# A change to a kernel

A Trainium2 kernel in Tile. Each change is traced through the code before it is run; then its result is given, and at the end why.

## The inputs

From the reference program:

~~~python
D_MODEL = 2048
BATCH = 1
SEQ = 256
DEPTH = 2
CHUNK = 64
N_MIXERS = 2
N_HEADS = 16
HEAD_DIM = D_MODEL // N_HEADS
Q_BLOCK = 128
SGU_CHUNK = 128
SGU_WIDTH = D_MODEL
SGU_GROUPS = 16
SGU_GROUP_DIM = SGU_WIDTH // SGU_GROUPS
D_FF = 4 * D_MODEL
N_FOX = (DEPTH + 1) // 2
N_SGU = DEPTH // 2
EPS = 1e-6
NEG_INF = -1e30
kernel_name = "fox_gmlp_interleaved_hybrid"
_drawn_inputs = setup_inputs
def setup_inputs(seed: int = 0) -> dict:
    key = jax.random.key(seed)
    ks = jax.random.split(key, 20)
    f32 = jnp.float32
    d_in = D_MODEL ** -0.5
    x = jax.random.normal(ks[0], (BATCH, SEQ, D_MODEL), f32)
    g_mix = 1.0 + 0.05 * jax.random.normal(ks[1], (DEPTH, D_MODEL), f32)
    g_mlp = 1.0 + 0.05 * jax.random.normal(ks[2], (DEPTH, D_MODEL), f32)
    fox_w_in = d_in * jax.random.normal(ks[3], (N_FOX, D_MODEL, 3 * D_MODEL + N_HEADS), f32)
    fox_b_f = jnp.linspace(2.0, 6.0, N_HEADS, dtype=f32)[None, :] + 0.1 * jax.random.normal(ks[4], (N_FOX, N_HEADS), f32)
    fox_g_q = 1.0 + 0.05 * jax.random.normal(ks[5], (N_FOX, HEAD_DIM), f32)
    fox_g_k = 1.0 + 0.05 * jax.random.normal(ks[6], (N_FOX, HEAD_DIM), f32)
    fox_w_out = d_in * jax.random.normal(ks[7], (N_FOX, D_MODEL, D_MODEL), f32)
    sgu_w_in = d_in * jax.random.normal(ks[8], (N_SGU, D_MODEL, 2 * SGU_WIDTH), f32)
    sgu_b_in = 0.02 * jax.random.normal(ks[9], (N_SGU, 2 * SGU_WIDTH), f32)
    sgu_g_v = 1.0 + 0.05 * jax.random.normal(ks[10], (N_SGU, SGU_GROUPS, SGU_GROUP_DIM), f32)
    sgu_w_s = 0.5 * SGU_CHUNK ** -0.5 * jax.random.normal(ks[11], (N_SGU, SGU_GROUPS, SGU_CHUNK, SGU_CHUNK), f32)
    sgu_b_s = 1.0 + 0.1 * jax.random.normal(ks[12], (N_SGU, SGU_GROUPS, SGU_CHUNK), f32)
    sgu_w_out = SGU_WIDTH ** -0.5 * jax.random.normal(ks[13], (N_SGU, SGU_WIDTH, D_MODEL), f32)
    mlp_w1 = d_in * jax.random.normal(ks[14], (DEPTH, D_MODEL, D_FF), f32)
    mlp_w2 = 0.5 * D_FF ** -0.5 * jax.random.normal(ks[15], (DEPTH, D_FF, D_MODEL), f32)
    return {"x": x, "g_mix": g_mix, "g_mlp": g_mlp,
            "fox_w_in": fox_w_in, "fox_b_f": fox_b_f, "fox_g_q": fox_g_q, "fox_g_k": fox_g_k, "fox_w_out": fox_w_out,
            "sgu_w_in": sgu_w_in, "sgu_b_in": sgu_b_in, "sgu_g_v": sgu_g_v, "sgu_w_s": sgu_w_s, "sgu_b_s": sgu_b_s, "sgu_w_out": sgu_w_out,
            "mlp_w1": mlp_w1, "mlp_w2": mlp_w2}
def setup_inputs(seed=0):
    import zlib
    import numpy as np
    out = dict(_drawn_inputs(seed))
    spreads = {}
    factors = {'fox_g_q': 3.941, 'fox_g_k': 4.481, 'sgu_b_in': 5.017, 'sgu_g_v': 6.966}
    for name, (base, spread) in spreads.items():
        noise = np.random.default_rng([zlib.crc32(name.encode()), seed]).standard_normal(out[name].shape)
        drawn = base * np.exp(spread * noise) if base else spread * noise
        out[name] = __import__('jax').numpy.asarray(drawn.astype(out[name].dtype))
    for name, factor in factors.items():
        out[name] = (out[name] * factor).astype(out[name].dtype)
    return out
~~~

## The kernel

This version passes the check below. Parts that the changes do not touch are left out, as marked.

~~~python
from contextlib import ExitStack
from itertools import chain, islice
import concourse.bass as bass
import concourse.tile as tile
from concourse import mybir
from concourse.masks import make_identity
F32 = mybir.dt.float32
F32R = mybir.dt.float32r
AF = mybir.ActivationFunctionType
ALU = mybir.AluOpType
AX = mybir.AxisListType
P = 128
D = 2048
S = 256
NT = S // P
KB = D // P
HEADS = 16
HD = D // HEADS
DFF = 4 * D
NSL = 512
GH = 4
EPS = 1e-6
NEG_INF = -1e30
C_GMIX0, C_GMLP0, C_GMIX1, C_GMLP1 = 0, 16, 32, 48
C_GQ, C_GK, C_GV, C_BU, C_BF = 64, 65, 66, 82, 98
N_PAR = 114
HALF = 1024
STAGE_BUFS = 4
SPLIT_BUFS = 4
SPLIT_AHEAD = 3
LOAD_AHEAD = SPLIT_AHEAD + STAGE_BUFS - 1
MC = 8
class Build:
# ... lines 34 to 40 stand in the diff
        self.split = {}
        self.staged = {}
    def load(self, i):
        if i >= len(self.halves) or i in self.staged or callable(self.halves[i]):
            return
        st = self.p_stage.tile([P, HALF], F32, name="w_stage")
        self.staged[i] = st
        src = self.halves[i]
        for sl in self.pieces(i):
            self.nc.sync.dma_start(out=st[:, sl], in_=src[:, sl])
    def sum_up(self, i):
        for fn in self.sums.get(i, ()):
            fn()
    def split_hi(self, i):
# ... lines 55 to 58 left out
        hi = self.p_split.tile([P, HALF], F32R, name="w_hi", bufs=SPLIT_BUFS + 1)
        self.split[i] = [hi, None]
        for sl in self.pieces(i):
            self.nc.scalar.copy(out=hi[:, sl], in_=self.staged[i][:, sl])
    def split_lo(self, i):
        if i >= len(self.halves):
            return
        st, hi = self.staged[i], self.split[i][0]
        lo = self.split[i][1] = self.p_split.tile([P, HALF], F32R, name="w_lo")
        for sl in self.pieces(i):
            self.nc.vector.tensor_tensor(out=lo[:, sl], in0=st[:, sl], in1=hi[:, sl].bitcast(F32), op=ALU.subtract)
    def pieces(self, i):
        n = 2 if i < 2 else 1
        w = HALF // n
# ... lines 73 to 103 stand in the diff
        nc = self.nc
        hi, lo = self.split[i]
        o = getattr(self, opnd)
        ws = slice((kb % 8) * P, (kb % 8 + 1) * P)
        nc.tensor.matmul(out=acc, lhsT=hi[:, ws], rhs=o[:, kb, :, :].rearrange("p a s -> p (a s)"),
                         start=(kb == 0), stop=False)
        nc.tensor.matmul(out=acc[:, 0:S], lhsT=lo[:, ws], rhs=o[:, kb, 0, :], start=False, stop=(kb == KB - 1))
    def chunk_w(self, src, opnd, done):
        i = len(self.halves)
        self.halves += [src[:, 0:HALF], src[:, HALF:]]
        acc = []
        for h in range(2):
            def work(h=h):
                if not acc:
# ... lines 118 to 131 stand in the diff
        r = self.small.tile([P, n], F32, name=name)
        nc.vector.tensor_scalar(out=v, in0=ss, scalar1=inv, scalar2=EPS, op0=ALU.mult, op1=ALU.add)
        nc.gpsimd.tensor_tensor(out=r, in0=v, in1=self.mhalf[:, 0:n], op=ALU.pow)
        return r
    def square_sum(self, ss, t, n):
        junk = self.tmp.tile([P, 2, S], F32, name="m_a").rearrange("p a s -> p (a s)")
        self.nc.scalar.activation(out=junk, in_=self.x[:, t, n * NSL:(n + 1) * NSL], func=AF.Square,
                                  accum_out=ss[:, t, n:n + 1])
    def total_rsqrt(self, ss, key):
        tot = self.small.tile([P, NT], F32, name="tot_" + key)
        self.nc.vector.tensor_reduce(out=tot, in_=ss, axis=AX.X, op=ALU.add)
        self.r[key] = self.rsqrt(tot, NT, 1.0 / D, "r_" + key)
# ... lines 144 to 146 left out
    def put_scaled(self, src, gcol, kb):
        nc = self.nc
        g = self.par[:, gcol + kb:gcol + kb + 1]
        hi, lo = self.H[:, kb, 0, :], self.H[:, kb, 1, :]
        nc.scalar.activation(out=hi, in_=src, func=AF.Copy, scale=g)
        nc.vector.scalar_tensor_tensor(out=lo, in0=src, scalar=g, in1=hi.bitcast(F32), op0=ALU.mult, op1=ALU.subtract)
# ... lines 153 to 156 left out
    def residual(self, n, acc, scale, out=False):
        nc = self.nc
        for t in range(NT):
            w = NSL // 2 if out and n == 3 else NSL
            for a in range(0, NSL, w):
                c0 = n * NSL + a
                xs, part = self.x[:, t, c0:c0 + w], acc[t][:, a:a + w]
# ... lines 164 to 168 left out
                if out:
                    nc.sync.dma_start(out=self.out[t * P:(t + 1) * P, c0:c0 + w], in_=xs)
    def next_norm(self, n, step, gcol, key):
        nc = self.nc
        if n == 0:
            self.ss[key] = self.small.tile([P, NT, 4], F32, name="ss_" + key)
        for t in range(NT):
            self.square_sum(self.ss[key], t, n)
        def transposes():
            for i in range(2):
                ps = self.aux()
# ... lines 180 to 184 left out
                for j in range(2):
                    self.put_scaled(ps[:, j * S:(j + 1) * S], gcol, 4 * n + 2 * i + j)
            if n == 3:
                self.total_rsqrt(self.ss[key], key)
        return transposes
# ... lines 190 to 198 stand in the diff
                if u == 0:
                    last[g, w] = self.unit_x(src, "H", lambda acc, step, done=done: self.at(
                        step + 3, lambda: done(acc, step + 3)))
                else:
                    last[g, w] = self.unit_x(src, "H", done)
            s = last[g, 1] + (8 if g == 0 else 5)
            self.at(last[g, 1] + 3, self.fox_mask)
            self.at(s, lambda g=g: self.fox_scores(g, 0))
            self.at(s + 1, lambda g=g: self.fox_scores(g, 1))
            self.at(s + 1, lambda g=g: self.fox_softmax(g))
            self.at(s + 5, lambda g=g: self.fox_pT(g, 0))
# ... lines 210 to 220 stand in the diff
        nc = self.nc
        ss = self.small.tile([P, NT, 4], F32, name="ss_mix0")
        for t in range(NT):
            nc.sync.dma_start(out=self.x[:, t, :], in_=self.ins["x"][:, t * D:(t + 1) * D])
# ... lines 225 to 229 left out
        self.at(8, stats)
    def fox_f(self):
        nc = self.nc
# ... lines 233 to 239 stand in the diff
            self.put_parts(wf, f[:, :, 0, :], f[:, :, 1, :])
            i = self.ident[0:2 * HEADS, :]
            nc.vector.tensor_tensor(out=sel, in0=i[:, 0:HEADS], in1=i[:, HEADS:2 * HEADS], op=ALU.add)
        def products():
            ps = self.aux()
            for kb in range(KB):
                nc.tensor.matmul(out=ps[0:2 * HEADS, :], lhsT=f[:, kb, :, :].rearrange("p a h -> p (a h)"),
                                 rhs=self.H[:, kb, :, :].rearrange("p a s -> p (a s)"),
                                 start=(kb == 0), stop=(kb == KB - 1))
            nc.scalar.copy(out=z, in_=ps[0:2 * HEADS, :])
        def by_token():
            ps = self.zf = self.aux()
            for t in range(NT):
                for a in range(2):
                    nc.tensor.matmul(out=ps[:, t * HEADS:(t + 1) * HEADS], lhsT=z[:, a * S + t * P:a * S + (t + 1) * P],
                                     rhs=sel, start=(a == 0), stop=(a == 1))
        self.at(self.now + 4, parts)
        self.at(self.now + 6, products)
        self.at(self.now + 8, by_token)
    def fox_f_gate(self):
        nc = self.nc
        n = NT * HEADS
        T = lambda name: self.small.tile([P, n], F32, name=name)
# ... lines 263 to 278 left out
    def fox_c(self):
# ... lines 280 to 286 left out
        self.c = self.small.tile([P, NT * HEADS], F32, name="c_tok")
        nc.vector.tensor_copy(out=self.c, in_=ps[:, 0:NT * HEADS])
        pt = self.aux()
        nc.tensor.matmul(out=pt[0:HEADS, 0:S], lhsT=l0, rhs=self.UO, start=True, stop=False)
        nc.tensor.matmul(out=pt[0:HEADS, P:S], lhsT=l1, rhs=U, start=False, stop=True)
        nct = self.att.tile([P, GH, P], F32, name="tt0").rearrange("p h s -> p (h s)")[0:HEADS, 0:S]
        nc.vector.tensor_scalar(out=nct, in0=pt[0:HEADS, 0:S], scalar1=-1.0, scalar2=None, op0=ALU.mult)
        nc.gpsimd.dma_start(out=self.c_dram, in_=nct)
    def fox_bias(self, g):
        nc = self.nc
        self.cb = self.att.tile([P, GH, S], F32, name="cb")
        rows = self.c_dram[g * GH:(g + 1) * GH, :].rearrange("h s -> (h s)").unsqueeze(0)
        nc.gpsimd.dma_start(out=self.cb.rearrange("p h s -> p (h s)"), in_=rows.broadcast_to([P, GH * S]))
    def fox_mask(self):
        nc, cb = self.nc, self.cb
        t0 = self.t0 = self.att.tile([P, GH, P], F32, name="tt0")
        tri = self.tri.unsqueeze(1).broadcast_to([P, GH, P])
        nc.gpsimd.tensor_tensor(out=t0, in0=cb[:, :, 0:P], in1=tri, op=ALU.add)
        nc.gpsimd.tensor_tensor(out=cb[:, :, P:S], in0=cb[:, :, P:S], in1=tri, op=ALU.add)
    def fox_qk(self, g, w, acc, step):
        nc = self.nc
# ... lines 308 to 314 stand in the diff
        nc.vector.tensor_tensor(out=sq, in0=q, in1=q, op=ALU.mult)
        ss = self.small.tile([P, NT * GH], F32, name="ss_qk")
        nc.vector.tensor_reduce(out=ss, in_=sq, axis=AX.X, op=ALU.add)
        r = self.rsqrt(ss, NT * GH, 1.0 / HD, "r_qk")
        qT = self.att.tile([P, GH, S], F32, name=nm + "T")
        setattr(self, nm + "T", qT)
        def norm():
            nc.vector.tensor_tensor(out=sq, in0=q, in1=r.unsqueeze(2).broadcast_to([P, NT * GH, HD]), op=ALU.mult)
        def transposes():
            for hp in range(2):
                ps = self.aux()
                for j in range(2):
                    for t in range(NT):
                        nc.tensor.transpose(out=ps[:, j * S + t * P:j * S + (t + 1) * P],
                                            in_=sq[:, t * GH + 2 * hp + j, :], identity=self.ident)
# ... lines 330 to 344 left out
    def fox_scores(self, g, hp):
        nc = self.nc
        if hp == 0:
            self.s = self.att.tile([P, GH, S + P], F32, name="scores")
        p0, p1 = self.aux(), self.aux()
# ... lines 350 to 363 left out
    def fox_softmax(self, g):
# ... lines 365 to 374 left out
        def norm():
            nc.vector.reciprocal(out=rden, in_=den)
            for t, sl in enumerate(parts):
                w = sl.stop - sl.start
                nc.vector.tensor_tensor(out=s[:, :, sl], in0=s[:, :, sl],
                                        in1=rden[:, t, :].unsqueeze(2).broadcast_to([P, GH, w]), op=ALU.mult)
        self.at(self.now + 2, norm)
    def fox_pT(self, g, hp):
        nc = self.nc
        if hp == 0:
            self.pT = self.att.tile([P, GH, S + P], F32, name="probsT")
        for h in (2 * hp, 2 * hp + 1):
            ps = self.aux()
# ... lines 388 to 391 left out
    def fox_av(self, g, hp):
        nc = self.nc
        ps = self.aux()
        for j in range(2):
            h = 2 * hp + j
            nc.tensor.matmul(out=ps[:, j * S:(j + 1) * S], lhsT=self.v[:, 0, h * HD:(h + 1) * HD],
                             rhs=self.pT[:, h, 0:S], start=True, stop=False)
            nc.tensor.matmul(out=ps[:, j * S + P:(j + 1) * S], lhsT=self.v[:, 1, h * HD:(h + 1) * HD],
                             rhs=self.pT[:, h, S:S + P], start=False, stop=True)
# ... lines 401 to 413 stand in the diff
        acc = []
        index = {}
        def run(parts, new):
            for c, h in new:
                index[c, h] = len(self.halves)
                self.halves.append(srcs[c][:, h * HALF:(h + 1) * HALF])
            def work():
                if not acc:
                    if late:
                        acc.extend(self.acc()[:, 0:S] for _ in range(2))
                    else:
                        bank = self.acc()
                        acc.extend((bank[:, 0:S], bank[:, S:2 * S], bank))
                for c, a, b in parts:
                    for kb in range(a, b):
                        hi, lo = self.split[index[c, kb // 8]]
                        ws = slice((kb % 8) * P, (kb % 8 + 1) * P)
                        xh, xl = self.H[:, kb, 0, :], self.H[:, kb, 1, :]
# ... lines 432 to 438 stand in the diff
            run([(0, 8, 12), (1, 0, 4)], [(0, 1)])
            yield
            run([(1, 4, 12)], [(1, 0)])
            yield
            run([(0, 12, 16), (1, 12, 16)], [(1, 1)])
        else:
            for c in range(2):
                for h in range(2):
# ... lines 447 to 453 stand in the diff
        rb2 = self.rb.unsqueeze(1).broadcast_to([P, 2, S])
        def done(acc):
            a = self.tmp.tile([P, 2, S], F32, name="m_a")
            if len(acc) == 3:
                nc.vector.scalar_tensor_tensor(out=a, in0=acc[2].rearrange("p (b s) -> p b s", s=S), scalar=0.0, in1=rb2,
                                               op0=ALU.max, op1=ALU.mult)
            else:
                for j in range(2):
                    nc.vector.scalar_tensor_tensor(out=a[:, j, :], in0=acc[j], scalar=0.0, in1=self.rb,
                                                   op0=ALU.max, op1=ALU.mult)
            nc.scalar.activation(out=a, in_=a, func=AF.Square)
            o = self.A[:, 8 * (c % 2):8 * (c % 2) + 8, :, :].rearrange("p (q k) a s -> p q k a s", q=2)[:, :, p, :, :]
            nc.scalar.copy(out=o[:, :, 0, :], in_=a)
            self.at(self.now + 1, lambda: self.quarters(c, p, a, o))
        return done
# ... lines 469 to 481 stand in the diff
    def token_r(self, key):
        nc = self.nc
        r = self.r[key]
        dg = self.tmp.tile([P, 2, S], F32, name="m_a")[:, 0, :]
        for t in range(NT):
            nc.vector.tensor_scalar(out=dg[:, t * P:(t + 1) * P], in0=self.ident, scalar1=r[:, t:t + 1], scalar2=None,
                                    op0=ALU.mult)
# ... lines 489 to 515 stand in the diff
                ("p6", "Q", 1, "b22", summed(1), ((1, n0, ALU.add),)),
                ("p7", "R", 0, "b11", summed(2), ((1, n1, ALU.subtract),)),
                ("p5", "Q", 2, "b12", summed(0), ((0, n1, ALU.subtract), (1, n1, ALU.subtract))),
# ... lines 519 to 567 stand in the diff
            acc = []
            for q in range(2):
                for h in range(2):
                    i = len(self.halves)
                    self.halves.append(self.w2_quad(l, c, n, q)[:, h * HALF:(h + 1) * HALF])
                    def work(i=i, q=q, h=h, acc=acc, n=n):
                        if not acc:
                            acc.extend(self.acc() for _ in range(NT))
                        hi, lo = self.split[i]
                        order = [(k, t) for k in range(2) for t in range(NT)]
                        for k, t in order:
                            b = 8 * (c % 2) + 4 * q + 2 * h + k
                            xh, xl = (self.A[:, b, a, t * P:(t + 1) * P] for a in range(2))
                            ws = slice(k * NSL, (k + 1) * NSL)
# ... lines 582 to 593 stand in the diff
                    yield
    def first(self, l, c):
        for p in range(4):
            b = (l * MC + c) * 8 + p
            yield from self.pair_w3([self.ins["w1"][b], self.ins["w1"][b + 4]], self.relu2(c, p), late=c == p == 0)
    @staticmethod
    def merge(a, na, b, nb):
        i = j = 0
        while i < na or j < nb:
            if j >= nb or (i < na and i * nb <= j * na):
                next(a)
                i += 1
            else:
                next(b)
                j += 1
# ... lines 609 to 616 stand in the diff
            self.SC = self.sp.tile([P, 2, 4, 4, 2, P], F32R, name="SC")
        self.at(s0, begin)
        self.at(s0 + 3, lambda: self.token_r(key))
        def ended(n, step):
            self.at(step + 2, self.next_norm(n, step, gcol, nkey))
        for _ in self.first(l, 0):
# ... lines 623 to 640 stand in the diff
                        lambda acc, step, n=n: self.sgu_v(n, acc, step))
        self.at(s0 + 14, lambda: self.token_r("mix1"))
        for kb in range(16):
            self.chunk_w(ins["sgu_u"][kb], "H", lambda acc, step, kb=kb: self.sgu_u(kb, acc, step))
        self.out_proj("sgu_out", C_GMLP1, "mlp1")
    def sgu_load(self):
        nc = self.nc
        self.end_mix()
        self.sg = self.mix()
        self.wsT = self.sg.tile([P, 16, P], F32, name="wsT")
        nc.sync.dma_start(out=self.wsT, in_=self.ins["sgu_ws"])
        self.mixT = self.sg.tile([P, 16, S], F32, name="mixT")
        self.at(self.now + 5, lambda: nc.vector.tensor_tensor(
            out=self.wsT, in0=self.wsT, in1=self.UO[:, 0:P].unsqueeze(1).broadcast_to([P, 16, P]), op=ALU.mult))
    def sgu_v(self, n, acc, step):
        nc = self.nc
        r = self.r["mix1"]
        bv = self.sg.tile([P, NSL], F32, name="bv")
        bs = self.sg.tile([P, 4, P], F32, name="bs")
        nc.scalar.dma_start(out=bv, in_=self.ins["sgu_bv"][n])
        nc.scalar.dma_start(out=bs, in_=self.ins["sgu_bs"][n])
        v = self.sg.tile([P, NT, 4, HD], F32, name="v_sg")
        sq = self.sg.tile([P, NT, 4, HD], F32, name="v_sq")
# ... lines 664 to 677 left out
        def mix():
            for gp in range(2):
                ps = self.aux()
                for j in range(2):
                    g = 2 * gp + j
                    for t in range(NT):
                        nc.tensor.matmul(out=ps[:, j * S + t * P:j * S + (t + 1) * P], lhsT=sq[:, t, g, :],
                                         rhs=self.wsT[:, 4 * n + g, :], start=True, stop=True)
                for j in range(2):
                    g = 2 * gp + j
                    gv = self.par[:, C_GV + 4 * n + g:C_GV + 4 * n + g + 1]
                    nc.vector.scalar_tensor_tensor(
                        out=self.mixT[:, 4 * n + g, :].rearrange("p (t s) -> p t s", t=NT),
                        in0=ps[:, j * S:(j + 1) * S].rearrange("p (t s) -> p t s", t=NT), scalar=gv,
                        in1=bs[:, g, :].unsqueeze(1).broadcast_to([P, NT, P]), op0=ALU.mult, op1=ALU.add)
# ... lines 693 to 695 left out
    def sgu_u(self, kb, acc, step):
        nc = self.nc
        part = self.tmp.tile([P, 2, S], F32, name="m_a")[:, 0, :]
        a = self.sg.tile([P, S], F32, name="u_a", bufs=3)
        nc.scalar.copy(out=part, in_=acc[:, S:2 * S])
        nc.vector.tensor_tensor(out=a, in0=acc[:, 0:S], in1=part, op=ALU.add)
        nc.vector.tensor_tensor(out=a, in0=a, in1=self.rb, op=ALU.mult)
        def gelu():
            nc.scalar.activation(out=a, in_=a, func=AF.Gelu_apprx_tanh, bias=self.par[:, C_BU + kb:C_BU + kb + 1])
        def gate():
            nc.vector.tensor_tensor(out=a, in0=a, in1=self.mixT[:, kb, :], op=ALU.mult)
        def parts():
            self.put_parts(a, self.A[:, kb, 0, :], self.A[:, kb, 1, :])
        self.at(step + 1, gelu)
        self.at(step + 2, gate)
        self.at(step + 3, parts)
    def run(self):
        tc, nc, ins = self.tc, self.nc, self.ins
        with ExitStack() as ctx:
            pool = lambda name, bufs, **kw: ctx.enter_context(tc.tile_pool(name=name, bufs=bufs, **kw))
            const = pool("const", 1)
            self.p_stage = pool("stage", STAGE_BUFS)
            self.p_split = pool("split", SPLIT_BUFS)
            self.small = pool("small", 1)
# ... lines 720 to 731 stand in the diff
            self.par = const.tile([P, N_PAR], F32, name="par")
            self.c_dram = dram.tile([HEADS, S], F32, name="c_dram")
            self.ident = const.tile([P, P], F32, name="ident")
            self.tri = const.tile([P, P], F32, name="tri")
            self.UO = const.tile([P, 2 * P], F32, name="UO")
            self.mhalf = const.tile([P, 8], F32, name="mhalf")
# ... lines 738 to 744 stand in the diff
            staged = [i for i, src in enumerate(self.halves) if not callable(src)]
            self.loads = {}
            for m, i in enumerate(staged):
                if m >= LOAD_AHEAD:
                    self.loads.setdefault(staged[m - STAGE_BUFS] - SPLIT_AHEAD + 1, []).append(i)
            with tc.manual_schedule():
                nc.scalar.dma_start(out=self.par, in_=ins["par"])
                nc.vector.memset(self.UO, 1.0)
                nc.vector.memset(self.mhalf, -0.5)
                xT = self.xT = self.p_a.tile([P, 2 * KB * S], F32, name="A")
                for i in range(KB // 2):
                    sl = slice(2 * i * S, 2 * (i + 1) * S)
                    nc.sync.dma_start(out=xT[:, sl], in_=ins["xT"][:, sl])
                    if i < STAGE_BUFS:
                        self.load(i)
                nc.scalar.copy(out=self.gq, in_=self.mhalf[:, 0:1])
                warm = self.aux()
# ... lines 762 to 769 left out
                for i in range(STAGE_BUFS, LOAD_AHEAD):
                    self.load(i)
                for i in range(SPLIT_AHEAD):
                    self.h_init(i)
                    self.split_hi(i)
                    self.split_lo(i)
# ... lines 776 to 784 stand in the diff
                        self.load(j)
                    if i + SPLIT_AHEAD < KB // 2:
                        self.h_init(i + SPLIT_AHEAD)
# ... lines 788 to 798 stand in the diff
    return v.reshape(n * 4, P, 4 * NSL)
def _w_chunks(w):
    n = w.shape[1] // P
    return w.reshape(KB, P, n, P).transpose(2, 1, 0, 3).reshape(n, P, KB * P)
def _lay_out(i):
    import numpy as np
    cols = lambda a: np.reshape(a, (-1, P)).T
    wi = i["fox_w_in"][0]
    qkv = wi[:, :3 * D].reshape(D, 3, 4, NSL).transpose(0, 2, 1, 3).reshape(D, 3 * D)
    sw, sb = i["sgu_w_in"][0], i["sgu_b_in"][0]
    par = [cols(i["g_mix"][0]), cols(i["g_mlp"][0]), cols(i["g_mix"][1]), cols(i["g_mlp"][1]),
           cols(i["fox_g_q"][0]), cols(i["fox_g_k"][0]), cols(i["sgu_g_v"][0]), cols(sb[:D]),
           np.broadcast_to(i["fox_b_f"][0], (P, HEADS))]
    x = i["x"][0]
    a = {
        "x": x.reshape(NT, P, D).transpose(1, 0, 2).reshape(P, NT * D),
        "xT": x.T.reshape(KB, P, S).transpose(1, 0, 2).reshape(P, KB * S),
        "par": np.concatenate(par, axis=1),
        "fox_in": _x_chunks(qkv),
        "fox_f": wi[:, 3 * D:].reshape(KB, P, HEADS).transpose(1, 0, 2).reshape(P, KB * HEADS),
        "fox_out": _x_chunks(i["fox_w_out"][0]),
# ... lines 820 to 829 left out
def kernel(**inputs):
# ... lines 831 to 835 left out
    arrays, ins = {}, {}
    for name, a in laid.items():
        arrays[f"in_{name}"] = a
        ins[name] = nc.dram_tensor(f"in_{name}", a.shape, mybir.dt.from_np(a.dtype), kind="ExternalInput").ap()
# ... lines 840 to 844 left out
~~~

## The check

Each version is built for the chip and then run in the instruction-level simulator with its race detector on. The run must end, and the outputs must be finite and agree with the reference within bounds. A version can fail by a data race, a semaphore race, a deadlock, NaN or inf, wrong values, a read of memory that it has not written, or a refusal by the build. The simulator fills memory that was never written with NaN and refuses most reads of bytes that still belong to an earlier tile. Tile gives a tile its slot at its first write; tiles of one tag take their slots in the order in which the code first writes them, while other ready work may be reordered; a deadlock over slots is found when the kernel is built.

## Change 1, to the kernel above

~~~diff
--- before.py
+++ after.py
@@ -34,7 +34,10 @@
     def __init__(self, tc, ins, out):
         self.tc, self.nc, self.ins, self.out = tc, tc.nc, ins, out
         self.halves = []
-        self.steps = []
+        self.seq = []
+        self.steps = 0
+        self.side = None
+        self.behind = {}
         self.sums = {}
         self.quads = {}
         self.tasks = {}
@@ -73,31 +76,46 @@
         return [slice(j * w, (j + 1) * w) for j in range(n)]
     def at(self, step, fn):
         self.tasks.setdefault(step, []).append(fn)
-    def unit_x(self, chunks, opnd, done, by_token=False):
+    def add(self, work, main=True):
+        self.seq.append((main, work))
+        if main:
+            self.steps += 1
+            if self.side:
+                self.side()
+    def beside(self, steps, start, count, end):
+        given = [0]
+        def side():
+            want = count * (self.steps - start) // (end - start)
+            while given[0] < min(want, count):
+                given[0] += 1
+                next(steps)
+        self.side = side
+    def no_side(self, steps):
+        self.side = None
+        assert next(steps, None) is None
+    def unit_x(self, chunks, opnd, done, k_first=0):
         nc = self.nc
         acc = []
         for c, src in enumerate(chunks):
             for h in range(2):
                 i = len(self.halves)
                 self.halves.append(src[:, h * HALF:(h + 1) * HALF])
-                def work(i=i, k0=c * 4 + h * 2):
+                def work(i=i, k0=k_first + c * 4 + h * 2):
                     if not acc:
                         acc.extend(self.acc() for _ in range(NT))
                     hi, lo = self.split[i]
                     o = getattr(self, opnd)
                     order = [(k, t) for k in range(2) for t in range(NT)]
-                    if by_token and k0 == KB - 2:
-                        order.sort(key=lambda kt: kt[1])
                     for k, t in order:
                         kb = k0 + k
                         ws = slice(k * NSL, (k + 1) * NSL)
                         xh = o[:, kb, 0, t * P:(t + 1) * P]
                         xl = o[:, kb, 1, t * P:(t + 1) * P]
-                        nc.tensor.matmul(out=acc[t], lhsT=xh, rhs=hi[:, ws], start=(kb == 0), stop=False)
+                        nc.tensor.matmul(out=acc[t], lhsT=xh, rhs=hi[:, ws], start=(kb == k_first), stop=False)
                         nc.tensor.matmul(out=acc[t], lhsT=xh, rhs=lo[:, ws], start=False, stop=False)
                         nc.tensor.matmul(out=acc[t], lhsT=xl, rhs=hi[:, ws], start=False, stop=(kb == KB - 1))
-                self.steps.append(work)
-        last = len(self.steps) - 1
+                self.add(work)
+        last = self.steps - 1
         self.at(last, lambda: done(acc, last))
         return last
     def mm_w(self, i, acc, kb, opnd):
@@ -118,14 +136,16 @@
                     acc.append(self.acc())
                 for kb in range(8 * h, 8 * h + 8):
                     self.mm_w(i + h, acc[0], kb, opnd)
-            self.steps.append(work)
-        last = len(self.steps) - 1
+            self.add(work)
+        last = self.steps - 1
         self.at(last, lambda: done(acc[0], last))
         return last
     def acc(self):
         return self.p_acc.tile([P, NSL], F32, name="acc")
     def aux(self):
         return self.p_aux.tile([P, NSL], F32, name="aux")
+    def sum_bank(self, name):
+        return self.p_sum.tile([P, NSL], F32, name=name)
     def rsqrt(self, ss, n, inv, name):
         nc = self.nc
         v = self.small.tile([P, n], F32, name=name + "_v")
@@ -190,9 +210,14 @@
     def fox(self):
         nc, ins = self.nc, self.ins
         last = {}
+        side = self.fox_out_first()
         for g in range(4):
             for w in range(3):
                 u = g * 3 + w
+                if u == 7:
+                    for p in range(4):
+                        self.at(self.steps - 3 + 2 * p, lambda p=p: self.fox_sums(p))
+                    self.beside(side, self.steps + 5, 28, 12 * KB // 2 - 3)
                 src = [ins["fox_in"][u * 4 + c] for c in range(4)]
                 done = (lambda acc, step, g=g, w=w: self.fox_qk(g, w, acc, step)) if w < 2 else (
                     lambda acc, step, g=g: self.fox_v(g, acc, step))
@@ -210,11 +235,31 @@
             self.at(s + 6, lambda g=g: self.fox_pT(g, 1))
             self.at(s + 7, lambda g=g: self.fox_av(g, 0))
             self.at(s + 8, lambda g=g: self.fox_av(g, 1))
+        self.no_side(side)
         self.at(2, self.x_norm)
         self.at(9, self.alloc_a)
         self.at(3, self.fox_f)
         self.at(12, self.fox_f_gate)
         self.at(14, self.fox_c)
+    def fox_sums(self, p):
+        if p == 0:
+            self.SC = self.att.tile([P, 4, 4, 2, P], F32R, name="SC")
+        o = self.A[:, p:p + 5:4, :, :]
+        a = self.tmp.tile([P, 2, S], F32, name="m_a")
+        self.nc.vector.tensor_tensor(out=a, in0=o[:, :, 0, :].bitcast(F32), in1=o[:, :, 1, :].bitcast(F32), op=ALU.add)
+        s = self.tmp.tile([P, 2, S], F32, name="m_a").rearrange("p a (t s) -> p (a t) s", t=NT)
+        self.quarter_sums(a, s, self.SC[:, p, :, :, :])
+    def fox_out_first(self):
+        free = {}
+        w = self.ins["fox_out"]
+        for n in range(4):
+            def src(b, n=n):
+                q, h = int(b[1]) - 1, int(b[2]) - 1
+                return w[n * 4 + q].rearrange("p (k c) -> p k c", k=4)[:, :, h * S:(h + 1) * S]
+            yield from self.sum_unit(src, lambda q, t: (lambda k: tuple(
+                self.A[:, 4 * q + k, a, t * P:(t + 1) * P] for a in range(2))), lambda m: (lambda k: tuple(
+                    self.SC[:, k, m, a, :] for a in range(2))), (n * NSL, n * NSL + S), S, free,
+                lambda name: self.sum_bank("Q" if name == "Q" else "R"), main=False)
     def alloc_a(self):
         self.A = self.p_a.tile([P, KB, 2, S], F32R, name="A")
     def x_norm(self):
@@ -233,7 +278,7 @@
         wf = self.att.tile([P, GH, S + P], F32, name="scores").rearrange("p h s -> p (h s)")
         wf = wf[:, 0:KB * HEADS].rearrange("p (k h) -> p k h", h=HEADS)
         nc.sync.dma_start(out=wf, in_=self.ins["fox_f"].rearrange("p (k h) -> p k h", h=HEADS))
-        f = self.att.tile([P, KB, 2, HEADS], F32R, name="f_parts")
+        f = self.att.tile([P, KB, 2, HEADS], F32R, name="tt0")
         sel = self.small.tile([2 * HEADS, HEADS], F32, name="sel")
         z = self.att.tile([P, GH, S + P], F32, name="probsT").rearrange("p h s -> p (h s)")[0:2 * HEADS, 0:2 * S]
         def parts():
@@ -308,7 +353,8 @@
         r0 = self.r["mix0"]
         nm = "qk"[w]
         q = self.att.tile([P, NT * GH, HD], F32, name="qk_nat")
-        sq = self.att.tile([P, NT * GH, HD], F32, name="qk_sq")
+        sq = self.att.tile([P, GH, S + P], F32, name="scores").rearrange("p h s -> p (h s)")
+        sq = sq[:, 0:NT * GH * HD].rearrange("p (n d) -> p n d", d=HD)
         for t in range(NT):
             nc.scalar.activation(out=q[:, t * GH:(t + 1) * GH, :].rearrange("p h d -> p (h d)"), in_=acc[t],
                                  func=AF.Copy, scale=r0[:, t:t + 1])
@@ -401,13 +447,13 @@
         kb = g * GH + 2 * hp
         src = ps.rearrange("p (h s) -> p h s", s=S)
         self.put_parts(src, self.A[:, kb:kb + 2, 0, :], self.A[:, kb:kb + 2, 1, :])
-    def out_proj(self, name, gcol, key):
+    def out_proj(self, name, gcol, key, first=0):
         for n in range(4):
             def done(acc, step, n=n):
                 self.residual(n, acc, None)
                 tr = self.next_norm(n, step, gcol, key)
                 self.at(step + (2 if n < 3 else 1), tr)
-            self.unit_x([self.ins[name][n * 4 + c] for c in range(4)], "A", done)
+            self.unit_x([self.ins[name][n * 4 + c] for c in range(first, 4)], "A", done, first * 4)
     def pair_w3(self, srcs, done, late=False):
         nc = self.nc
         i = len(self.halves)
@@ -432,7 +478,7 @@
                         nc.tensor.matmul(out=acc[c], lhsT=hi[:, ws], rhs=xh, start=(kb == 0), stop=False)
                         nc.tensor.matmul(out=acc[c], lhsT=hi[:, ws], rhs=xl, start=False, stop=False)
                         nc.tensor.matmul(out=acc[c], lhsT=lo[:, ws], rhs=xh, start=False, stop=(kb == KB - 1))
-            self.steps.append(work)
+            self.add(work)
         if late:
             run([(0, 0, 8)], [(0, 0)])
             yield
@@ -447,7 +493,7 @@
                     run([(c, 8 * h, 8 * h + 8)], [(c, h)])
                     if (c, h) != (1, 1):
                         yield
-        self.at(len(self.steps) - 1, lambda: done(acc))
+        self.at(self.steps - 1, lambda: done(acc))
         yield
     def relu2(self, c, p):
         nc = self.nc
@@ -469,13 +515,14 @@
     def quarters(self, c, p, a, o):
         nc = self.nc
         nc.vector.tensor_tensor(out=o[:, :, 1, :], in0=a, in1=o[:, :, 0, :].bitcast(F32), op=ALU.subtract)
-        s = self.sp.tile([P, 4, P], F32, name="sums")
+        self.quarter_sums(a, self.sp.tile([P, 4, P], F32, name="sums"), self.SC[:, c % 2, p, :, :, :])
+    def quarter_sums(self, a, s, d):
+        nc = self.nc
         a11, a21, a12, a22 = a[:, 0, 0:P], a[:, 0, P:S], a[:, 1, 0:P], a[:, 1, P:S]
         nc.vector.tensor_tensor(out=s[:, 0], in0=a22, in1=a21, op=ALU.subtract)
         nc.vector.scalar_tensor_tensor(out=s[:, 1], in0=s[:, 0], scalar=-1.0, in1=a11, op0=ALU.mult, op1=ALU.subtract)
         nc.vector.tensor_tensor(out=s[:, 2], in0=a11, in1=a21, op=ALU.subtract)
         nc.vector.tensor_tensor(out=s[:, 3], in0=a12, in1=s[:, 1], op=ALU.add)
-        d = self.SC[:, c % 2, p, :, :, :]
         nc.scalar.copy(out=d[:, :, 0, :], in_=s)
         self.at(self.now + 1, lambda: nc.vector.tensor_tensor(out=d[:, :, 1, :], in0=s, in1=d[:, :, 0, :].bitcast(F32),
                                                               op=ALU.subtract))
@@ -489,27 +536,28 @@
         ps = self.aux()
         nc.tensor.matmul(out=ps[:, 0:S], lhsT=self.UO[:, P:2 * P], rhs=dg, start=True, stop=True)
         nc.scalar.copy(out=self.rb, in_=ps[:, 0:S])
-    def add_x(self, t, n, bank, op=ALU.add, out=False):
-        for a in range(0, NSL, NSL // 2 if out == 2 else NSL):
-            w = NSL // 2 if out == 2 else NSL
-            xs = self.x[:, t, n * NSL + a:n * NSL + a + w]
+    def add_x(self, t, col, width, bank, op=ALU.add, out=0):
+        w = width // max(out, 1)
+        for a in range(0, width, w):
+            xs = self.x[:, t, col + a:col + a + w]
             self.nc.vector.tensor_tensor(out=xs, in0=xs, in1=bank[:, a:a + w], op=op)
             if out:
-                self.nc.sync.dma_start(out=self.out[t * P:(t + 1) * P, n * NSL + a:n * NSL + a + w], in_=xs)
+                self.nc.sync.dma_start(out=self.out[t * P:(t + 1) * P, col + a:col + a + w], in_=xs)
     def w2_quad(self, l, c, n, q):
         return self.ins["w2"][((l * MC + c) // 2 * 4 + n) * 4 + c % 2 * 2 + q]
-    def sum_unit(self, l, c, u, out):
-        nc = self.nc
-        n0, n1 = 2 * u, 2 * u + 1
+    def mlp_unit(self, l, c, u, out):
+        return self.sum_unit(
+            lambda b: self.w2_quad(l, c, 2 * u + int(b[2]) - 1, int(b[1]) - 1),
+            lambda q, t: (lambda k: tuple(self.A[:, 8 * (c % 2) + 4 * q + k, a, t * P:(t + 1) * P] for a in range(2))),
+            lambda m: (lambda k: tuple(self.SC[:, c % 2, k, m, a, :] for a in range(2))),
+            (2 * u * NSL, (2 * u + 1) * NSL), NSL, self.free,
+            lambda name: self.sum_bank(name) if name in "QR" else self.acc(), out=out)
+    def sum_unit(self, src, blk, summed, cols, width, free, new_bank, out=False, main=True):
+        nc = self.nc
+        n0, n1 = cols
         bank, quad = {}, {}
         first, last = {}, {}
-        def blk(q, t):
-            def get(k):
-                b = 8 * (c % 2) + 4 * q + k
-                return self.A[:, b, 0, t * P:(t + 1) * P], self.A[:, b, 1, t * P:(t + 1) * P]
-            return get
-        def summed(n):
-            return lambda k: (self.SC[:, c % 2, k, n, 0, :], self.SC[:, c % 2, k, n, 1, :])
+        nk = HALF // width
         plan = (("p1", "Q", 0, "b11", blk(0, 0), ((0, n0, ALU.add),)),
                 ("p3", "C12", 0, "b22", summed(3), ((0, n1, ALU.add),)),
                 ("p2", "C11", 0, "b21", blk(1, 0), ((0, n0, ALU.add),)),
@@ -519,49 +567,52 @@
                 ("p4", "R", 1, "b21", blk(1, 1), ((1, n0, ALU.add),)))
         ends = {(0, n0, "C11"): 1, (0, n1, "Q"): 1, (1, n0, "R"): 2, (1, n1, "Q"): 1}
         for name, bname, before, b, x, adds in plan:
-            for j in range(2):
+            for j in range(4 // nk):
                 i = len(self.halves)
                 self.halves.append(lambda b=b, j=j: quad[b][:, j * HALF:(j + 1) * HALF])
                 def work(i=i, j=j, bname=bname, before=before, x=x):
                     if bname not in bank:
-                        bank[bname] = self.aux() if bname in "QR" else self.acc()
+                        bank[bname] = new_bank(bname)[:, 0:width]
                     hi, lo = self.split[i]
-                    for k in range(2):
-                        xh, xl = x(2 * j + k)
-                        ws = slice(k * NSL, (k + 1) * NSL)
+                    for k in range(nk * j, nk * j + nk):
+                        xh, xl = x(k)
+                        ws = slice((k - nk * j) * width, (k - nk * j + 1) * width)
                         for m, (s, w) in enumerate(((xh, hi), (xh, lo), (xl, hi))):
-                            nc.tensor.matmul(out=bank[bname], lhsT=s, rhs=w[:, ws], start=(before == j == k == m == 0),
-                                             stop=(j == k == 1 and m == 2), skip_group_check=True)
-                self.steps.append(work)
-                step = len(self.steps) - 1
+                            nc.tensor.matmul(out=bank[bname], lhsT=s, rhs=w[:, ws], start=(before == k == m == 0),
+                                             stop=(k == 3 and m == 2), skip_group_check=True)
+                step = len(self.seq)
                 first.setdefault(name, step)
                 last[name] = step
-                if j == 1:
+                if j == 4 // nk - 1:
                     for t, n, op in adds:
-                        self.at(step + 1, lambda t=t, n=n, op=op, bname=bname: self.add_x(
-                            t, n, bank[bname], op, out and ends.get((t, n, bname), 0)))
+                        self.behind.setdefault(step + 1, []).append(lambda t=t, n=n, op=op, bname=bname: self.add_x(
+                            t, n, width, bank[bname], op, out and ends.get((t, n, bname), 0)))
+                self.add(work, main)
                 yield
-        def load(b, n, q):
-            t = quad[b] = self.sp.tile([P, 2 * HALF], F32, name=b)
-            nc.sync.dma_start(out=t, in_=self.w2_quad(l, c, n, q))
+        def tile_of(b):
+            return quad[b].rearrange("p (k c) -> p k c", k=4) if len(src(b).shape) == 3 else quad[b]
+        def load(b):
+            quad[b] = self.sp.tile([P, 4 * width], F32, name=b)
+            nc.sync.dma_start(out=tile_of(b), in_=src(b))
         ahead = dict(b11=9, b22=9, b21=9, b12=13)
-        for b, n, q, use, free in (("b11", n0, 0, "p1", "p7"), ("b22", n1, 1, "p3", "p6"), ("b21", n0, 1, "p2", "p4"),
-                                   ("b12", n1, 0, "p2", "p5")):
-            step = max(first[use] - SPLIT_AHEAD - ahead[b], self.free.get(b, 0), 0)
-            self.quads.setdefault(step, []).append(lambda b=b, n=n, q=q: load(b, n, q))
-            self.free[b] = last[free] - SPLIT_AHEAD + 1
+        for b, use, end in (("b11", "p1", "p7"), ("b22", "p3", "p6"), ("b21", "p2", "p4"), ("b12", "p2", "p5")):
+            step = max(first[use] - SPLIT_AHEAD - ahead[b], free.get(b, 0), 0)
+            self.quads.setdefault(step, []).append(lambda b=b: load(b))
+            free[b] = last[end] - SPLIT_AHEAD + 1
             if b == "b12":
                 self.quads.setdefault(step + 3, []).append(lambda: nc.gpsimd.dma_start(
-                    out=quad["b12"], in_=self.w2_quad(l, c, n0, 0), accum_op=ALU.add))
+                    out=tile_of("b12"), in_=src("b11"), accum_op=ALU.add))
         def sums(o, x, y, op):
             return lambda: nc.vector.tensor_tensor(out=quad[o], in0=quad[x], in1=quad[y], op=op)
         def dma_sum(o, x):
             return lambda: nc.gpsimd.dma_start(out=quad[o], in_=quad[x], accum_op=ALU.add)
-        t2 = first["p6"] - 1
+        t2 = max(first["p6"] - 1, last["p3"] + 1)
+        t4 = max(t2 + 2, last["p2"] + 1)
+        t3 = max(t2, first["p7"] - 1)
+        assert t2 <= first["p6"] and t3 <= first["p7"] and t4 < first["p4"]
         self.sums.setdefault(t2, []).append(sums("b22", "b22", "b12", ALU.add))
-        self.sums.setdefault(first["p7"] - 1, []).append(sums("b11", "b22", "b11", ALU.subtract))
-        self.sums.setdefault(t2 + 2, []).append(dma_sum("b21", "b22"))
-        assert t2 > last["p3"] and t2 + 1 > last["p2"] and first["p7"] - 1 > last["p1"]
+        self.sums.setdefault(t3, []).append(sums("b11", "b22", "b11", ALU.subtract))
+        self.sums.setdefault(t4, []).append(dma_sum("b21", "b22"))
     def plain_unit(self, l, c, u, out, ended):
         nc = self.nc
         for n in (2 * u, 2 * u + 1):
@@ -582,12 +633,12 @@
                             for m, (s, w) in enumerate(((xh, hi), (xh, lo), (xl, hi))):
                                 nc.tensor.matmul(out=acc[t], lhsT=s, rhs=w[:, ws], start=(q == h == k == m == 0),
                                                  stop=(q == h == k == 1 and m == 2))
-                    self.steps.append(work)
+                    self.add(work)
                     if (q, h) == (1, 1):
-                        step = len(self.steps) - 1
+                        step = self.steps - 1
                         def done(acc=acc, n=n, step=step):
                             for t in range(NT):
-                                self.add_x(t, n, acc[t], out=out)
+                                self.add_x(t, n * NSL, NSL, acc[t], out=int(out))
                             if ended:
                                 ended(n, step)
                         self.at(step, done)
@@ -609,8 +660,8 @@
         for g in (a, b):
             assert next(g, None) is None
     def mlp(self, l, key, gcol, nkey):
-        s0 = len(self.steps)
-        self.free = dict.fromkeys(("b11", "b12", "b21", "b22"), s0 + 1)
+        s0 = self.steps
+        self.free = dict.fromkeys(("b11", "b12", "b21", "b22"), len(self.seq) + 1)
         def begin():
             self.end_mix()
             self.sp = self.mix()
@@ -623,18 +674,18 @@
             pass
         for c in range(MC):
             if c < MC - 1:
-                second = chain(self.sum_unit(l, c, 0, False), self.sum_unit(l, c, 1, False))
+                second = chain(self.mlp_unit(l, c, 0, False), self.mlp_unit(l, c, 1, False))
                 self.merge(self.first(l, c + 1), 16, second, 28)
                 continue
             out = nkey is None
-            self.merge(self.plain_unit(l, c, 0, out, None if out else ended), 8, self.sum_unit(l, c, 1, out), 14)
+            self.merge(self.plain_unit(l, c, 0, out, None if out else ended), 8, self.mlp_unit(l, c, 1, out), 14)
             if not out:
-                e = len(self.steps) - 1
+                e = self.steps - 1
                 for n in range(2, 4):
                     self.at(e - 1 + n, lambda n=n, e=e: self.at(e + 1 + n, self.next_norm(n, 0, gcol, nkey)))
     def sgu(self):
         nc, ins = self.nc, self.ins
-        s0 = len(self.steps)
+        s0 = self.steps
         self.at(s0 + 1, self.sgu_load)
         for n in range(4):
             self.unit_x([ins["sgu_v"][n * 4 + c] for c in range(4)], "H",
@@ -720,12 +771,13 @@
             self.tmp = pool("tmp", 2)
             dram = pool("dram", 1, space=bass.MemoryType.DRAM)
             self.p_acc = pool("acc", 4, space=bass.MemoryType.PSUM)
-            self.p_aux = pool("aux", 4, space=bass.MemoryType.PSUM)
+            self.p_aux = pool("aux", 2, space=bass.MemoryType.PSUM)
+            self.p_sum = pool("sum", 1, space=bass.MemoryType.PSUM)
             self.p_a = pool("a", 1)
             mix = ctx.enter_context(ExitStack())
             self.mix = lambda: mix.enter_context(tc.tile_pool(name="mix", bufs=1))
             self.end_mix = mix.close
-            self.att = self.mix()
+            self.att = self.sp = self.mix()
             self.ss, self.r = {}, {}
             self.H = const.tile([P, KB, 2, S], F32R, name="H")
             self.x = const.tile([P, NT, D], F32, name="x_res")
@@ -738,7 +790,7 @@
             self.gq = const.tile([P, 1], F32, name="gq")
             self.rb = const.tile([P, S], F32, name="rb")
             self.fox()
-            self.out_proj("fox_out", C_GMLP0, "mlp0")
+            self.out_proj("fox_out", C_GMLP0, "mlp0", 2)
             self.mlp(0, "mlp0", C_GMIX1, "mix1")
             self.sgu()
             self.mlp(1, "mlp1", None, None)
@@ -776,9 +828,10 @@
                 nc.vector.tensor_scalar(out=self.gq, in0=self.par[:, C_GQ:C_GQ + 1], scalar1=float(HD) ** -0.5,
                                         scalar2=None, op0=ALU.mult)
                 self.split_hi(SPLIT_AHEAD)
-                i = 0
-                while i < len(self.steps) or any(s >= i for s in self.tasks):
-                    self.now = i
+                now = -1
+                for i, (main, work) in enumerate(self.seq):
+                    now += main
+                    self.now = now
                     for fn in self.quads.get(i, ()):
                         fn()
                     for j in self.loads.get(i, ()):
@@ -788,11 +841,16 @@
                     self.split_lo(i + SPLIT_AHEAD)
                     self.sum_up(i + SPLIT_AHEAD + 1)
                     self.split_hi(i + SPLIT_AHEAD + 1)
-                    if i < len(self.steps):
-                        self.steps[i]()
-                    for fn in self.tasks.get(i, ()):
+                    work()
+                    for fn in chain(self.behind.get(i, ()), self.tasks.get(now, ()) if main else ()):
                         fn()
-                    i += 1
+                for fn in self.behind.get(len(self.seq), ()):
+                    fn()
+                while any(s > now for s in self.tasks):
+                    now += 1
+                    self.now = now
+                    for fn in self.tasks.get(now, ()):
+                        fn()
 def _x_chunks(w):
     n = w.shape[1] // NSL
     v = w.reshape(4, 4, P, n, NSL).transpose(3, 0, 2, 1, 4)
~~~

### Trace

1. The hunks in order.
 - `__init__`: `steps` becomes a counter of main steps. `seq` holds all work, and `behind` is keyed by seq index.
 - `add`, `beside`, `no_side`: they interleave side work. `unit_x` gains `k_first`.
 - `chunk_w`: uses `add`. `sum_bank`: PSUM tags "Q" and "R" of the new pool "sum".
 - `fox`: `fox_sums` tasks and a side generator from u == 7.
 - `fox_sums`, `fox_out_first`: fill `SC` and run the seven-product scheme over A blocks 0..7.
 - `fox_f`: `f` takes tag "tt0". `fox_qk`: `sq` takes tag "scores".
 - `out_proj`: `first`; `pair_w3`: `add`.
 - `quarter_sums` is split out; `add_x` takes a column and a width.
 - `sum_unit` is made generic; the t2/t3/t4 sums are recomputed.
 - `plain_unit`, `mlp`, `sgu`: counters only.
 - `run`: aux 4 to 2 banks, the sum pool, `sp` = `att`, `out_proj(..., 2)`, and a loop over `seq`.

2. Do halves and seq stay aligned? `unit_x` appends one half and then calls `self.add(work)`, which appends to seq before `self.side()` appends its own half and work. So `split[i]` belongs to seq[i]. `chunk_w` appends two halves at once, but only in `sgu`, after `no_side` has cleared `side`.

3. Side positions. At u == 7 `self.steps` is 56, so start = 61, end = 12*16/2-3 = 93, count 28. `want` = 28*(steps-61)//32: steps 62 gives 0, 63 gives 1, 69 gives 7, 70 still 7, 93 gives 28. Hence there is one main step between any two side steps, and two between units. Unit 1 has p1, p3, p2, p6, p7, p5, p4 at seq 63, 65, 67, 69, 71, 73, 75; unit 2 begins at 78. `no_side` resumes the generator after its 28th yield and it ends, so the assert holds.

4. Does C11 wait for C12 in the single "R" bank? Both names map to "R". C12 is written at seq 65, and its `add_x` sits in `behind[66]`, which runs with the main step. C11 is first written at seq 67, after that read in code order. R starts at 71, after C11's add at 68. Q's last read is at 74 and the next Q starts at 78. No slot cycle arises.

5. Quad tiles. t2 = max(68, 66) = 68, t4 = max(70, 68) = 70, t3 = max(68, 70) = 70; the asserts hold. `sum_up(70)` runs at loop 66. The next b22 load is at max(80-12, 67) = 68, after both readers of the old b22. The next b11 is at max(66, 69) = 69, after `split_lo(71)` at loop 68. The next b12 is at 71, and its accumulate at 74 comes before the sum at loop 79. These are ordered by the code positions.

6. Weights of the side units. `_x_chunks` lays out (n, chunk, P, k, 512), so `w[n * 4 + q]` split by k and sliced `h * S` gives blocks 4q..4q+3 and 256 columns. That matches `self.A[:, 4 * q + k, ...]`. `start=(before == k == m == 0)` opens each bank once.

7. Are A blocks 0..7 ready for `fox_sums`? Group 1 has last[1,1] = 39 and s = 44, so `fox_av` runs at 51 and 52. `fox_sums` runs at 53, 55, 57, 59, and the lo parts finish at 60. The first use of `SC`, in p3, follows main step 63. The two "m_a" tiles are released by the next step, before the following pair. This part closes.

8. Reused tags. `f` is 16*2*16*4 = 2048 bytes, equal to tt0; it is read at step 9, before `nct` at 14. `sq` in "scores": `wf` is read at 7, and the first `sq` is written at 10. Scores of group 0 live from 23 to 29; the next `fox_qk` is at 31. The timing of `norm` and `transposes` is in lines left out, but the scores need their qT and kT.

9. Space. PSUM: 4 + 2 + 2 = 8 banks. In the mix region the fox tiles printed are cb 4, tt0 2, qk_nat 4, scores 6, probsT 6, qT and kT 8, SC 16 and quads 16 KiB, which is 62, plus a v tile whose allocation is left out. The MLP already held 32 + 2 + 32 = 66 KiB. The whole total cannot be formed from the print.

10. Two aux banks: `fox_scores` takes two in one call, and most printed users take one and drain it. `zf` lives from step 11 to the gate at 12; the drain lines there are partly left out.

11. `out_proj` with `first=2`: are blocks 8..15 written before it reads them? `fox` has 12 units of 8 main steps, so `out_proj` starts at main step 96. Its first unit now has two chunks, four steps: 96 (kb 8, 9), 97 (10, 11), 98 (12, 13), 99 (14, 15), from `k0=k_first + c * 4 + h * 2`.

12. The writers of blocks 12..15 are in group 3: u = 10 ends at last[3,1] = 87, so `s = last[g, 1] + (8 if g == 0 else 5)` = 92. `self.at(s + 7, lambda g=g: self.fox_av(g, 0))` is main step 99 and writes kb 12 and 13. `s + 8` is 100 and writes kb 14 and 15. In the loop `work()` precedes the tasks of its step. So the matmuls of step 98 read `o[:, 12, ...]` one step before any instruction writes it, and step 99 reads 14 and 15 one step early.

13. Does anything close that? Side work is `main=False` and does not move `now`. Before the change the first unit had eight steps, with kb 12 at step 102 and 14 at 103, after 99 and 100. Dependencies follow code order, so no wait on a later write is made. `alloc_a` only creates A; blocks 12..15 of this tile have no earlier writer, and the slot under tag "A" held `xT` before.

14. Forecast: slots, sums and weight layout close. The first fault met is certain in code order: `out_proj` n = 0 at main step 98 reads A blocks 12 and 13 before `fox_av(3, 0)` writes them. Those bytes are unwritten in this tile or still belong to `xT`, so the read should be refused before wrong values could be compared.

Verdict before the run: it reads memory that it has not written, or goes out of bounds (chance of passing: 4 in 100).

### Result

The version read memory that it had not written, or went out of bounds.

~~~text
RuntimeError: Attempt to read data for sbuf tensor A_408 (id: 75) accessed memory that's uninitialized
~~~

## Trying a fix

Step 12 found this fault: `A_408` is the tile of tag "A", whose blocks 12 to 15 `out_proj` reads at steps 98 and 99, before `fox_av` at 99 and 100. The first reads must move to 100 and 101; interleaving two units does so without moving the attention tasks.

~~~diff
--- before.py
+++ after.py
@@ -94,5 +94,8 @@
         self.side = None
         assert next(steps, None) is None
-    def unit_x(self, chunks, opnd, done, k_first=0):
+    def unit_x(self, *args):
+        *_, last = self.x_steps(*args)
+        return last
+    def x_steps(self, chunks, opnd, done, k_first=0):
         nc = self.nc
         acc = []
@@ -116,7 +119,9 @@
                         nc.tensor.matmul(out=acc[t], lhsT=xl, rhs=hi[:, ws], start=False, stop=(kb == KB - 1))
                 self.add(work)
+            if c < len(chunks) - 1:
+                yield
         last = self.steps - 1
         self.at(last, lambda: done(acc, last))
-        return last
+        yield last
     def mm_w(self, i, acc, kb, opnd):
         nc = self.nc
@@ -449,4 +454,5 @@
         self.put_parts(src, self.A[:, kb:kb + 2, 0, :], self.A[:, kb:kb + 2, 1, :])
     def out_proj(self, name, gcol, key, first=0):
+        units = []
         for n in range(4):
             def done(acc, step, n=n):
@@ -454,5 +460,10 @@
                 tr = self.next_norm(n, step, gcol, key)
                 self.at(step + (2 if n < 3 else 1), tr)
-            self.unit_x([self.ins[name][n * 4 + c] for c in range(first, 4)], "A", done, first * 4)
+            units.append(self.x_steps([self.ins[name][n * 4 + c] for c in range(first, 4)], "A", done, first * 4))
+        for n in (0, 1, 0, 1) if first else ():
+            next(units[n])
+        for unit in units:
+            for _ in unit:
+                pass
     def pair_w3(self, srcs, done, late=False):
         nc = self.nc
~~~

Units 0 and 1 read blocks 8 to 11 at steps 96 to 99. Blocks 12, 13 are then read at 100 and 14, 15 at 101, each after its writer in code order. Halves are still appended with their work. Four `acc` banks are open together, exactly the pool; the previous ones are likely drained at 95. Completion moves to 101 and 103, and `H` is still ready for the MLP at 112. The remaining risk is a hidden value or race fault in the side products. Chance of passing: 83 in 100.

The patched version passed the check.

The pass confirms that reads at 100 and 101 follow their writes; the patched version was not run on a chip. The patch cures the fault and keeps the change, but leaves no spare `acc` bank from step 98 to 101. "must move to 100 and 101" holds only while the writers stay put. "still ready for the MLP at 112" is inexact: blocks 12 to 15 of `H` are written in step 112's tasks and first read at 115. The draining at 95 was a guess at left-out lines.

## Why change 1 failed

The deciding rule is about code order: Tile draws dependencies from the traced order of accesses, so a later write gives an earlier read no wait. `work()` runs before the tasks of its own step, so even a write in the same step is too late. The four steps on blocks 0 to 7 had kept the later reads behind their writers. A chip would be harmed too: the products would take old SBUF bytes (not run).

The trace in hindsight. The forecast was right. Steps 11 and 12 decided it, and step 13 rightly adds that the full eight-step unit protected these reads earlier. Step 1 is too short where it says "counters only": `plain_unit` also calls `add_x` with a column and a width, and `mlp` now calls `mlp_unit`. Neither plays a part in the fault.

Step 14 left open whether the bytes were unwritten or still `xT`'s; the message says uninitialized. Space and the two aux banks in steps 9 and 10 rested partly on left-out lines. The patched version leaves the pools and the tile sizes as they were and passed, so both points held under the check.

To carry over. When a change drops the first part of a loop that reads blocks in order, recount the step at which each remaining block is read against the step at which its writer is scheduled, including whether work or tasks come first within a step.
